# A change to a kernel

A Trainium2 kernel in raw Bass. Each change is traced through the code before it is run; then its result is given, and at the end why.

## The inputs

From the reference program:

~~~python
D_MODEL = 1024
BATCH = 1
SEQ = 256
DEPTH = 1
MEM_LEN = 256
HEAD_DIM = 64
LRU_WIDTH = D_MODEL // 2
LRU_BLOCKS = 8
LRU_BLOCK_W = LRU_WIDTH // LRU_BLOCKS
CONV_W = 4
LRU_C = 8.0
MOBA_HEADS = 4
MOBA_WIDTH = MOBA_HEADS * HEAD_DIM
MOBA_BLOCK = 256
MOBA_TOPK = 3
Q_CHUNK = 128
MEM_HEADS = 4
MEM_WIDTH = MEM_HEADS * HEAD_DIM
MIX_WIDTH = LRU_WIDTH + MOBA_WIDTH + MEM_WIDTH
IN_WIDTH = 2 * LRU_WIDTH + 3 * MOBA_WIDTH + MEM_WIDTH
D_FF = ((8 * D_MODEL // 3 + 127) // 128) * 128
NORM_EPS = 1e-6
DEPTH_2 = 2
CHUNK = 64
Q_BLOCK = 128
EPS = 1e-6
MAX_OFFSET = 4096
HG_HEADS = 4
HG_DK = 128
HG_DV = 128
HG_WIDTH = HG_HEADS * HG_DV
MLA_HEADS = 8
MLA_NOPE = 64
MLA_ROPE = 32
MLA_V = 64
MLA_Q_LORA = 384
MLA_KV_LORA = 256
MLA_DQK = MLA_NOPE + MLA_ROPE
MLA_WIDTH = MLA_HEADS * MLA_V
ROPE_BASE = 10000.0
N_EXPERTS = 16
N_GROUPS = 4
EXPERTS_PER_GROUP = N_EXPERTS // N_GROUPS
TOPK_GROUPS = 1
TOP_K = 2
D_EXPERT = 512
IN_COLS = int(sum(IN_SIZES))
_drawn_inputs = setup_inputs
def setup_inputs(seed=0):
    out = dict(first_inputs(seed))
    for name, value in second_inputs(seed + 1).items():
        if name != "x":
            out[name + "_2"] = value
    return out
def setup_inputs(seed=0):
    import zlib
    import numpy as np
    out = dict(_drawn_inputs(seed))
    spreads = {}
    factors = {'ffn1_norm': 3.167,
     'mix_norm': 4.784,
     'mem_norm': 8.0,
     'lru_a_b': 27.211,
     'lru_x_b': 21.348,
     'moba_q_norm': 6.528,
     'moba_k_norm': 4.124,
     'mem_q_norm': 5.165,
     'mem_k_norm': 8.0,
     'ffn2_norm': 3.191,
     'norm1_g_2': 4.068,
     'hg_lb_logits_2': 4.631,
     'hg_norm_g_2': 29.069,
     'q_norm_g_2': 21.704,
     'kv_norm_g_2': 19.268,
     'final_g_2': 8.724,
     'lru_conv_b': 3.359,
     'norm2_g_2': 8.0,
     'router_bias_2': 8.0}
    for name, (base, spread) in spreads.items():
        noise = np.random.default_rng([zlib.crc32(name.encode()), seed]).standard_normal(out[name].shape)
        drawn = base * np.exp(spread * noise) if base else spread * noise
        out[name] = __import__('jax').numpy.asarray(drawn.astype(out[name].dtype))
    for name, factor in factors.items():
        out[name] = (out[name] * factor).astype(out[name].dtype)
    return out
~~~

## The kernel

This version passes the check below. Parts that the changes do not touch are left out, as marked.

~~~python
from contextlib import ExitStack
import numpy as np
import concourse.bass as bass
from concourse import mybir
F32 = mybir.dt.float32
F32R = mybir.dt.float32r
I32 = mybir.dt.int32
U8 = mybir.dt.uint8
ALU = mybir.AluOpType
ACT = mybir.ActivationFunctionType
AX = mybir.AxisListType
P = 128
SEQ = 256
T = SEQ // P
D = 1024
# ... lines 16 to 27 left out
NE, NG, EPG, DE = 16, 4, 4, 512
# ... lines 29 to 41 left out
ORDER = ("u0", "d0", "d1", "g0", "g1", "u1")
FIRST = ("u0", "g0", "g1", "u1", "d0", "d1")
HALF, QUART = P // 2, P // 4
WIDE = (3, 6, 9, 12)
NARROW = tuple(p for p in range(1, NE) if p not in WIDE)
QUARTER = (2, 5, 8, 11, 14, 15)
N_HALF = len(NARROW) - len(QUARTER)
# ... lines 49 to 55 left out
def build(nc, a):
    ctx = ExitStack()
    with ctx:
# ... lines 59 to 62 left out
        bank = [ctx.enter_context(nc.psum_tensor(f"bank{i}", [P, 512], F32)) for i in range(8)]
# ... lines 64 to 66 left out
        xn = sb("xn", [P, T, D])
# ... lines 68 to 72 left out
        gbc = sb("gbc", [P, D])
# ... lines 74 to 104 left out
        def view(at, *shape):
            n = int(np.prod(shape))
            assert at + n <= ARENA, (at, shape)
            v = arena[:, at:at + n]
            if len(shape) == 2:
                v = v.rearrange("p (a b) -> p a b", b=shape[1])
            if len(shape) == 3:
                v = v.rearrange("p (a b c) -> p a b c", b=shape[1], c=shape[2])
            if len(shape) == 4:
                v = v.rearrange("p (a b c d) -> p a b c d", b=shape[1], c=shape[2], d=shape[3])
            return v
# ... lines 116 to 193 left out
        hgate = xn[:, 0, :].rearrange("p (h s) -> p h s", h=HGH)
        vh = xn[:, 1, :].rearrange("p (t c) -> p t c", t=T)
        cb = view(0, NE, SEQ)
        sel = view(4096, NE, P)
        ep = view(6144, HGH * SEQ)
        combT = view(7168, SEQ)[0:NE, :]
        xg = view(0, KC, PICKS)
        xw_quarter = view(5120, KC, QUART)
# ... lines 202 to 207 stand in the diff
        own_rank = view(7442, 1)
        above = view(7456, NE)
        turned_order = view(7472, NE)
        order_i = view(7488, 2, NE).bitcast(I32)
# ... lines 212 to 217 left out
        put = rounded("put", 18432, SEQ)
        ye_half = view(16384, 512)
        ye_quarter = view(16384, SEQ)
# ... lines 221 to 226 left out
        before = view(24096, P)
# ... lines 228 to 236 left out
        def slots_of(e):
            return P if e in WIDE else QUART if e in QUARTER else HALF
# ... lines 239 to 242 left out
        acc = bank[0:4]
# ... lines 244 to 340 left out
        tiles_used = sem("tiles_used")
# ... lines 342 to 346 left out
                return w[:, 0:3 * QL].rearrange("p (k n) -> p k n", k=3)
            if kind in (512, 1024):
                return w.rearrange("p (k n) -> p k n", n=kind)
            return w[:, 0:KC * kind].rearrange("p (k n) -> p k n", k=KC)
# ... lines 351 to 360 stand in the diff
            if e == 1 and kind in FIRST[0:4]:
                return 6 + FIRST.index(kind)
            if kind in ("d0", "d1"):
                return 6 * NE - 2 + ("d0", "d1").index(kind) if e == NE - 1 else 10 + 6 * (e - 1) + ORDER.index(kind)
            return 10 + 6 * (e - 2) + ORDER.index(kind)
        def wide_tile(kind, e):
            return 6 * WIDE.index(e) + FIRST.index(kind)
# ... lines 368 to 387 left out
        def _(sp):
# ... lines 389 to 392 left out
            def load(pos, src, i=0, step=RING):
                if not (isinstance(i, int) and pos < RING):
                    sp.wait_ge(tiles_used, step * i + (pos - RING + 1))
# ... lines 396 to 405 left out
            for entry in stream:
# ... lines 407 to 410 left out
                if len(entry) == 4:
# ... lines 412 to 424 left out
                    def gate_up(p, e, i=0):
                        load(pos + tile_of("g0", p), half(gate, e, 0), i, STEP)
                        load(pos + tile_of("g1", p), half(gate, e, 1), i, STEP)
                        load(pos + tile_of("u1", p), half(up, e, 1), i, STEP)
                    def down_up(p, e, e_before, i=0):
                        load(pos + tile_of("u0", p), half(up, e, 0), i, STEP)
                        load(pos + tile_of("d0", p - 1), down_half(e_before, 0), i, STEP)
                        load(pos + tile_of("d1", p - 1), down_half(e_before, 1), i, STEP)
# ... lines 433 to 465 left out
                def step(i, c, first=False):
                    if pos or not first:
                        load(pos + ffn_pos(n, "gate", c), gate(i, c), i)
                    load(pos + ffn_pos(n, "up", c), up(i, c), i)
                    if not first:
# ... lines 471 to 488 left out
            sp.dma_start(a["out"][0].rearrange("(t p) d -> p t d", p=P), xn[:, :, :]).then_inc(s["out_stored"], 16)
# ... lines 490 to 493 left out
            def link(ins):
                done[0] += 1
                ins.then_inc(s["pool_chain"], 1)
                pool.wait_ge(s["pool_chain"], done[0])
# ... lines 498 to 578 left out
        def _(act):
            A = act.activation
            def used(name):
                pos = place[name[0]] + name[1] if isinstance(name, tuple) else place[name]
                act.wait_ge(tiles_used, pos + 1)
            squares = [0]
            def square(t, half):
                act.wait_ge(s["x"], squares[0] + 1)
# ... lines 587 to 594 left out
            def rows(t):
# ... lines 596 to 598 left out
                A(xn[:, t, c], x[:, t, c], ACT.Copy, scale=stat[:, 4, t:t + 1]).then_inc(s["xn_act"], 1)
# ... lines 600 to 623 left out
            def every_token(l):
                pos0 = place[f"moe.{l}"]
                def step(e, i=0):
                    act.wait_ge(tiles_used, RING * i + (pos0 + tile_of("g1", e) + 1))
# ... lines 628 to 654 left out
            def split(name, after=None, halves=(0, 1)):
# ... lines 656 to 658 left out
                for half in halves:
                    c = slice(half * TILE // 2, (half + 1) * TILE // 2)
                    A(mix_hi(name)[:, c], ring[:, pos % RING, c], ACT.Copy).then_inc(s["mix_hi"], 1)
            def ffn_begin(name, halves=(0, 1)):
                pos = place[name]
                act.wait_ge(ring_full[pos % RING], 16 * (pos // RING + 1))
                for half in halves:
                    c = slice(half * TILE // 2, (half + 1) * TILE // 2)
                    A(w_hi[:, 0, c], ring[:, pos % RING, c], ACT.Copy).then_inc(s["w_hi"], 1)
            def ffn(name, n, base, between=None):
                pos0 = place[name]
                def split(i, q):
                    act.wait_ge(ring_full[(pos0 + q) % RING], 16 * i + 16 * ((pos0 + q) // RING + 1))
                    if q >= 2:
                        act.wait_ge(tiles_used, RING * i + (pos0 + q - 1))
                    for half in range(2):
                        c = slice(half * TILE // 2, (half + 1) * TILE // 2)
                        A(w_hi[:, q % 2, c], ring[:, (pos0 + q) % RING, c], ACT.Copy).then_inc(s["w_hi"], 1)
                def silu(i, c):
                    p = c % 2
                    act.wait_ge(tiles_used, RING * i + (pos0 + ffn_pos(n, "gate", c) + 1))
# ... lines 680 to 682 left out
                def hidden(i, c):
                    act.wait_ge(s["product"], 2 * i + (base + c + 1))
# ... lines 685 to 704 left out
            def sparse(l):
                pos0 = place[f"moe.{l}"]
                def consumed(kind, e, i=0):
                    act.wait_ge(tiles_used, STEP * i + (pos0 + tile_of(kind, e) + 1))
                def hi(kind, e, i=0):
                    at, j = pos0 + tile_of(kind, e), wide_tile(kind, e)
# ... lines 711 to 713 left out
                    else:
                        act.wait_ge(tiles_used, STEP * i + (pos0 + tile_of(FIRST[j % 6 + 3], e) + 1 - STEP))
                    for half in range(2):
                        c = slice(half * TILE // 2, (half + 1) * TILE // 2)
# ... lines 718 to 722 left out
                def window(e, i=0):
                    off = act.value_load(order_i[0:1, 1, bass.ds(TURN * i + e, 1)], min_val=0, max_val=T * SEQ)
                    act.wait_ge(s["w_psum"], TURN * i + (NE * l + e))
                    if e in WIDE:
                        A(pick_own, pick[:, :, bass.ds(off, P)].bitcast(F32), ACT.Copy).then_inc(s["pick_own"], 1)
                        A(xw_parts[0][:, :, :], xg[:, :, bass.ds(off, P)], ACT.Copy)
                        A(xw_wide, xg[:, :, bass.ds(off, P)], ACT.Copy).then_inc(s["wide_in"], 1)
                    else:
# ... lines 731 to 734 left out
                        A(input_of(e), xg[:, :, bass.ds(off, n)], ACT.Copy).then_inc(s["narrow_in"], 1)
                def silu(e, i=0):
                    n = 4 * slots_of(e)
                    consumed("g1", e, i)
                    if e:
                        act.wait_ge(s["m_prod"], TURN * i + (NE * l + e))
                    A(small_a[:, 0, 0:n], bank[4][:, 0:n], ACT.Silu).then_inc(s["m_silu"], 1)
                def hid_high(e, i=0):
                    act.wait_ge(s["m_hidT"], TURN * i + (NE * l + e + 1))
                    if e in WIDE:
                        A(hidT_hi, bank[4][:, :], ACT.Copy).then_inc(s["m_hid_hi"], 1)
                    else:
                        A(hidT_quarter if e in QUARTER else hidT_half, bank[4][:, 0:4 * slots_of(e)], ACT.Copy).then_inc(s["m_hid_hi"], 1)
                def ye_high(e, i=0):
                    consumed("d1", e, i)
                    if e:
                        act.wait_ge(s["scattered"], TURN * i + (NE * l + e))
                    if e in WIDE:
                        for half in range(2):
                            ins = A(ye_parts[:, 0, half * 512:(half + 1) * 512], bank[6 + half][:, :], ACT.Copy)
                    elif e in QUARTER:
                        ins = A(ye_quarter, bank[6][:, 0:SEQ], ACT.Copy)
                    else:
                        ins = A(ye_half, bank[6][:, :], ACT.Copy)
                    ins.then_inc(s["ye_hi"], 1)
                def pos_copies(b):
                    for n in range(4):
                        act.wait_ge(s["pos_bc"], 8 * l + 4 * b + n + 1)
                        A(pos_bc[:, 8 * b + 2 * n:8 * b + 2 * n + 2, :], two[n], ACT.Copy).then_inc(s["pos_out"], 1)
                def wide(e, i=0):
                    hi("g0", e, i)
                    ye_high(e - 1, i)
# ... lines 767 to 772 left out
                def half_behind_wide(e, i=0):
                    hi("d1", e - 1, i)
                    ye_high(e - 1, i)
# ... lines 776 to 778 left out
                def quarter(e, i=0):
                    ye_high(e - 1, i)
# ... lines 781 to 783 left out
                    if e + 1 in WIDE:
                        hi("u0", e + 1, i)
                    hid_high(e, i)
                for k in (0, 2, 4, 6):
                    expert_input(k)
# ... lines 789 to 798 stand in the diff
                with act.Fori(0, (NE - 4) // TURN) as i:
                    quarter(2, i)
                    wide(3, i)
# ... lines 802 to 808 stand in the diff
                    ins = A(dst[:, r, :], src(r), ACT.Exp, bias=stat[:, 4, r:r + 1], scale=scale,
                            accum_out=stat[:, 5, r:r + 1])
                return ins
            def gain(name, off=0):
                return lambda k: col(name, off + k)
# ... lines 814 to 821 left out
            roots = iter(range(1, 100))
            act.wait_ge(s["x_in"], 16)
            A(xn[:, 0, :], x[:, 0, :], ACT.Square, scale=D ** -0.5, accum_out=stat[:, 0, 0:1]).then_inc(s["sq"], 4)
            root_of(0, next(roots))
            rows(0)
            root_of(1, next(roots))
            rows(1)
            mem_root = next(roots)
# ... lines 830 to 867 left out
            root(next(roots))
# ... lines 869 to 911 left out
            for l in range(LAYERS):
# ... lines 913 to 959 left out
                root(next(roots))
# ... lines 961 to 1045 left out
                with act.Else():
                    every_token(l)
                    if l < LAYERS - 1:
                        for name, n in SLOT_COUNTS["act"]:
                            act.sem_inc(s[name], n)
            norm()
        @block.tensor
        def _(pe):
# ... lines 1054 to 1057 left out
            QUARTERS = ((0, 0), (0, 1), (1, 0), (1, 1))
            turns = [0]
            def turn(ks=range(KC), by_row=False):
# ... lines 1061 to 1065 left out
                for t, k in order:
                    pe.wait_ge(s["xn"], T * (turns[0] - 1) + t + 1 + (turns[0] > 1))
# ... lines 1068 to 1074 left out
            def turn_memory():
                pe.wait_ge(s["xn"], 1)
# ... lines 1077 to 1087 left out
            def by_feature(name, out, x_lo, turned=None):
# ... lines 1089 to 1093 left out
                for j, k in order:
                    if turned is not None and j == 0 and k % 2 == 0:
                        pe.wait_ge(s["hT_lo"], 4 * turned + k // 2 + 1)
                    for m, (wp, hp) in enumerate(PARTS):
                        ins = mm(out[:, j * SEQ:(j + 1) * SEQ], w[wp][:, k, j * P:(j + 1) * P], h_parts[hp][:, k, :],
                                 start=k == 0 and m == 0 and (turned is None or j == 0), stop=k == KC - 1 and m == 2,
                                 skip_group_check=turned is not None)
                ins.then_inc(tiles_used, 1)
            def by_token(name, out, x_lo):
# ... lines 1103 to 1109 left out
                ins.then_inc(tiles_used, 1)
            def rows_parts(name, l_parts, out, start, stop, half_done=None, by_quarter=False):
                w = (ring_tile(mix_hi(name).unsqueeze(1), 0, 1024), ring_tile(w_lo, place[name], 1024))
                pe.wait_ge(s["mix_lo"], split_no[name] + 1)
                if by_quarter:
# ... lines 1115 to 1122 left out
                    ins.then_inc(tiles_used, 1)
# ... lines 1124 to 1133 left out
                ins.then_inc(tiles_used, 1)
            def mem_product(name, out):
# ... lines 1136 to 1144 left out
                ins.then_inc(tiles_used, 1)
            def rows_product(pos, lhs, out, start, stop, i=0, by_quarter=False):
# ... lines 1147 to 1155 left out
                ins.then_inc(tiles_used, 1)
            def every_token(l):
                pos0 = place[f"moe.{l}"]
                def rows(kind, e, out, kh, i=0):
# ... lines 1160 to 1167 left out
                    ins.then_inc(tiles_used, 1)
                def down(e, i=0, first=False, last=False):
                    pe.wait_ge(s[f"full_dve.{l}"], 2 * i + (2 * e + 4))
                    h = small_b[:, :, :].rearrange("p a (b s) -> p (a b) s", b=2)
                    for kh, kind in enumerate(("d0", "d1")):
                        rows_product(pos0 + tile_of(kind, e), h[:, 2 * kh:2 * kh + 2, :], acc, first and kh == 0, last and kh == 1, i)
# ... lines 1174 to 1179 left out
                down(0, first=True)
# ... lines 1181 to 1187 left out
                down(NE - 1, last=True)
            def ffn(name, n, base, turned):
                pos0 = place[name]
                h_parts = (hT_hi, hT_lo)
                hid_parts = (hid_hi, hid_lo)
                def parts(i, q, kind):
                    pe.wait_ge(s["w_lo"], RING * i + (3 * base + q + 1))
                    return ring_tile(w_hi, q, kind), ring_tile(w_lo, pos0 + q, kind)
                def first(i, c, early=False):
# ... lines 1197 to 1199 left out
                    for b, kind in enumerate(("gate", "up")):
# ... lines 1201 to 1204 left out
                        for jj, k in order:
                            if early and b == 0 and jj == 0 and k % 2 == 0:
                                pe.wait_ge(s["hT_lo"], 4 * turned + k // 2 + 1)
                            for m, (wp, hp) in enumerate(PARTS):
                                ins = mm(bank[4 + 2 * p + b][:, jj * SEQ:(jj + 1) * SEQ], w[wp][:, k, jj * P:(jj + 1) * P],
                                         h_parts[hp][:, k, :], start=k == 0 and m == 0 and not (early and jj),
                                         stop=k == KC - 1 and m == 2, skip_group_check=early)
                        ins.then_inc(tiles_used, 1)
                def second(i, c, start=False, stop=False):
                    pe.wait_ge(s["hidden"], 2 * i + (base + c + 1))
                    w = parts(i, 3 * n - 1 if stop else 3 * c + 4, 1024)
                    for t, half in QUARTERS:
                        for kk in range(2):
                            for m, (hp, wp) in enumerate(PARTS):
                                h = hid_parts[hp][:, c % 2, kk * SEQ + t * P:kk * SEQ + (t + 1) * P]
                                ins = mm(acc[2 * t + half][:, :], h, w[wp][:, kk, half * 512:(half + 1) * 512],
                                         start=start and kk == 0 and m == 0, stop=stop and kk == 1 and m == 2)
                        if stop and (t, half) != QUARTERS[-1]:
                            ins.then_inc(s["acc_quarter"], 1)
                    ins.then_inc(tiles_used, 1)
                first(0, 0, early=True)
                j0, turns = loop_shape(n)
                for c in range(1, j0):
                    first(0, c)
                    second(0, c - 1, start=c == 1)
                with pe.Fori(0, turns) as i:
                    for c in (j0, j0 + 1):
                        first(i, c)
# ... lines 1233 to 1239 left out
            def sparse(l):
                pos0 = place[f"moe.{l}"]
                W6 = 6 * len(WIDE)
# ... lines 1243 to 1251 left out
                def parts(kind, e, n, i):
                    j = wide_tile(kind, e)
                    pe.wait_ge(s["moe_lo"], 6 * i + (W6 * l + j + 1))
                    return ring_tile(moe_hi, j, n), ring_tile(w_lo, pos0 + tile_of(kind, e), n)
                def whole(kind, e, n, i):
                    at = pos0 + tile_of(kind, e)
                    pe.wait_ge(ring_full[at % RING], 16 * TURN * i + 16 * (at // RING + 1))
                    return ring_tile(ring, at, n)
                def rows(kind, e, out, kh, i=0):
                    if e not in WIDE:
                        if e:
                            pe.wait_ge(s["narrow_in"], 2 * i + (len(NARROW) * l + NARROW.index(e) + 1))
# ... lines 1264 to 1272 left out
                        ins.then_inc(tiles_used, 1)
                        return
                    pe.wait_ge(s["wide_lo"], i + (len(WIDE) * l + WIDE.index(e) + 1))
# ... lines 1276 to 1280 left out
                    ins.then_inc(tiles_used, 1)
                def weights(e, i=0):
                    if e:
                        pe.wait_ge(s["pick_own"], TURN * i + ((NE - 1) * l + e))
                        if e - 1 in WIDE:
                            pe.wait_ge(s["m_hid_lo"], i + (len(WIDE) * l + WIDE.index(e - 1) + 1))
                        else:
                            pe.wait_ge(s["m_hid_hi"], TURN * i + (NE * l + e))
# ... lines 1289 to 1296 left out
                def down(e, i=0):
                    pe.wait_ge(s["m_hid_hi"], TURN * i + (NE * l + e + 1))
                    if e not in WIDE:
                        if e in QUARTER:
                            for kh, kind in enumerate(("d0", "d1")):
                                w = whole(kind, e, 1024, i)
                                for kk in range(2):
                                    for c in range(4):
                                        ins = mm(bank[6][c * QUART:(c + 1) * QUART, 0:SEQ],
                                                 hidT_quarter[:, (2 * kh + kk) * QUART:(2 * kh + kk + 1) * QUART],
                                                 w[:, kk, c * SEQ:(c + 1) * SEQ], start=kh == 0 and kk == 0, stop=kh == 1 and kk == 1)
                                ins.then_inc(tiles_used, 1)
                            return
                        h = hidT_half.rearrange("p (j s) -> p j s", j=2)
                        for kh, kind in enumerate(("d0", "d1")):
# ... lines 1312 to 1316 left out
                            ins.then_inc(tiles_used, 1)
                        return
                    pe.wait_ge(s["m_hid_lo"], i + (len(WIDE) * l + WIDE.index(e) + 1))
                    h = [z.rearrange("p (k s) -> p k s", k=4) for z in (hidT_hi, hidT_lo)]
                    for kh, kind in enumerate(("d0", "d1")):
# ... lines 1322 to 1327 left out
                        ins.then_inc(tiles_used, 1)
                def scatter(e, i=0, first=False, last=False):
                    pe.wait_ge(s["put"], TURN * i + (NE * l + e + 1))
                    pe.wait_ge(s["ye_hi"], TURN * i + (NE * l + e + 1))
                    if e in WIDE:
                        pe.wait_ge(s["ye_lo"], i + (len(WIDE) * l + WIDE.index(e) + 1))
                    if e in QUARTER:
                        for n in range(2):
                            for t in range(T):
# ... lines 1337 to 1344 stand in the diff
                                pe.wait_ge(s["put_round"], i + (len(QUARTER) * l + QUARTER.index(e) + 1))
                        ins.then_inc(s["scattered"], 1)
                        return
                    for t in range(T):
                        if e in WIDE:
                            for hl in range(2):
                                for half in range(2):
                                    ins = mm(acc[2 * t + half][:, :], put[:, t * P:(t + 1) * P], ye_parts[:, hl, half * 512:(half + 1) * 512],
                                             start=first and hl == 0, stop=last and hl == 1)
                        else:
                            for c in range(2):
                                ins = mm(acc[2 * t + c][:, :], put_narrow[c * HALF:(c + 1) * HALF, t * P:(t + 1) * P],
                                         ye_half[c * HALF:(c + 1) * HALF, :], start=first, stop=last)
                    ins.then_inc(s["scattered"], 1)
                def turn_hidden(e, i=0):
                    pe.wait_ge(s["m_prod"], TURN * i + (NE * l + e + 1))
                    for j in range(slots_of(e) // QUART):
                        ins = tr(bank[4][:, j * P:(j + 1) * P], hid[:, j * P:(j + 1) * P], ident[:, :])
                    ins.then_inc(s["m_hidT"], 1)
                def spread(b):
                    for n in range(4):
                        if b:
                            pe.wait_ge(s["pos_out"], 8 * l + n + 1)
                        for ee in range(2):
                            ins = mm(bank[n][:, ee * SEQ:(ee + 1) * SEQ], sel_r[0:NE, 8 * b + 2 * n + ee, :], posT[0:NE, :],
                                     start=True, stop=True)
                        ins.then_inc(s["pos_bc"], 1)
                def gate_up(e, i=0):
                    pe.wait_ge(s["w_slot"], TURN * i + (NE * l + e + 1))
# ... lines 1374 to 1385 stand in the diff
                weights(0)
                pe.wait_ge(s["xg_act"], (KC // 2) * (l + 1))
                order_rows(l, bank[6])
                pe.wait_ge(s["xg_dve"], (KC // 2) * l + 1)
                rows("u0", 0, bank[5], 0)
                gate_up(0)
                pe.wait_ge(s["routed"], 3 * l + 2)
                for t in range(T):
# ... lines 1394 to 1409 stand in the diff
                pe.wait_ge(s["pos_out"], 8 * l + 8)
                scatter(0, first=True)
                turn_hidden(1)
                with pe.Fori(0, (NE - 4) // TURN) as i:
# ... lines 1414 to 1422 stand in the diff
                pe.wait_ge(s["ada_sum"], ADA_OPS * (l + 1))
                for n, (row, half) in enumerate((4 * q + r, half) for q in range(3) for half in range(2) for r in range(4)):
                    g = 32 * (row % 4)
                    m = 2 * row + half
                    ins = mm(out[g:g + 32, half * FB:(half + 1) * FB], row_pick[:, 12 - row:44 - row], ada_cols(m),
                             start=n < 4, stop=n >= 16, skip_group_check=True)
# ... lines 1429 to 1455 left out
            pe.wait_ge(s["product"], n1)
# ... lines 1457 to 1486 left out
            rows_ = xn[:, :, :].rearrange("p t d -> p (t d)")
# ... lines 1488 to 1541 left out
            for l in range(LAYERS):
# ... lines 1543 to 1572 left out
                for n in range(2):
# ... lines 1574 to 1580 left out
                    ins.then_inc(tiles_used, 1)
# ... lines 1582 to 1725 left out
                pe.wait_ge(s["gbc"], 2 * l + 2)
                twice = member[:, 0:NE].unsqueeze(1).broadcast_to([P, 2, NE])
                mm(bank[1][:, NE:3 * NE].rearrange("p (a e) -> p a e", a=2), ones[:, :], twice, start=True, stop=False,
                   skip_group_check=True)
                mm(bank[1][:, 0:2 * NE], before, member, start=False, stop=False, skip_group_check=True)
                mm(bank[1][:, 2 * NE:3 * NE], ones[:, :], member[:, NE:2 * NE], start=False, stop=True, skip_group_check=True)\
                    .then_inc(s["counts"], 1)
# ... lines 1733 to 1738 left out
                with pe.Else():
# ... lines 1740 to 1751 left out
                    pe.sem_inc(s["acc_quarter"], 4)
                    if l < LAYERS - 1:
                        for name, n in SLOT_COUNTS["pe"]:
                            pe.sem_inc(s[name], n)
        @block.vector
        def _(v):
            done = [0]
            def link(ins):
                done[0] += 1
                ins.then_inc(s["dve_chain"], 1)
                v.wait_ge(s["dve_chain"], done[0])
            ts, tt, stt, cp = v.tensor_scalar, v.tensor_tensor, v.scalar_tensor_tensor, v.tensor_copy
            M, AD = ALU.mult, ALU.add
            def used(name):
                v.wait_ge(tiles_used, place[name] + 1)
            roots = [0]
            def inverse_root(n, width, meanwhile=None):
# ... lines 1769 to 1772 left out
                v.wait_ge(s["root"], roots[0])
# ... lines 1774 to 1778 left out
            squares = [0]
# ... lines 1780 to 1782 left out
            def mean_square(t):
                squares[0] += 1
                roots[0] += 1
                v.wait_ge(s["sq"], 2 * squares[0])
                stt(stat[:, 2, t:t + 1], stat[:, 0, t:t + 1], EPS, stat[:, 1, t:t + 1], AD, AD).then_inc(s["ms"], 1)
            def scale_of(t):
                ms, root, inv, fix = [stat[:, n, t:t + 1] for n in (2, 3, 4, 6)]
                v.wait_ge(s["root"], roots[0])
# ... lines 1791 to 1797 left out
                ts(xn[:, t, c], x[:, t, c], inv, None, M).then_inc(s["xn"], 1)
# ... lines 1799 to 1823 left out
            def every_token(l):
                pos0 = place[f"moe.{l}"]
                def step(e, i=0):
                    v.wait_ge(s[f"full_act.{l}"], i + (e + 2))
                    v.wait_ge(tiles_used, RING * i + (pos0 + tile_of("u1", e) + 1))
# ... lines 1829 to 1838 left out
                v.wait_ge(tiles_used, pos0 + 6 * NE)
# ... lines 1840 to 1857 left out
            def split(name):
                pos, j = place[name], split_no[name]
                for half in range(2):
                    v.wait_ge(s["mix_hi"], 2 * j + half + 1)
                    c = slice(half * TILE // 2, (half + 1) * TILE // 2)
                    ins = tt(w_lo[:, pos % RING, c], ring[:, pos % RING, c], mix_hi(name)[:, c].bitcast(F32), ALU.subtract)
                ins.then_inc(s["mix_lo"], 1)
            def ffn_begin(name, base):
                slot = place[name] % RING
                for half in range(2):
                    v.wait_ge(s["w_hi"], 6 * base + half + 1)
                    c = slice(half * TILE // 2, (half + 1) * TILE // 2)
                    ins = tt(w_lo[:, slot, c], ring[:, slot, c], w_hi[:, 0, c].bitcast(F32), ALU.subtract)
                ins.then_inc(s["w_lo"], 1)
            def ffn(name, n, base, between=()):
                pos0 = place[name]
                def split(i, q):
                    for half in range(2):
                        v.wait_ge(s["w_hi"], 2 * RING * i + (2 * (3 * base + q) + half + 1))
                        c = slice(half * TILE // 2, (half + 1) * TILE // 2)
                        slot = (pos0 + q) % RING
                        ins = tt(w_lo[:, slot, c], ring[:, slot, c], w_hi[:, q % 2, c].bitcast(F32), ALU.subtract)
                    ins.then_inc(s["w_lo"], 1)
                def product(i, c):
                    p = c % 2
                    v.wait_ge(s["silu"], 2 * i + (base + c + 1))
                    v.wait_ge(tiles_used, RING * i + (pos0 + ffn_pos(n, "up", c) + 1))
                    tt(small_a[:, p, :], small_a[:, p, :], bank[5 + 2 * p][:, :], M).then_inc(s["product"], 1)
# ... lines 1886 to 1907 left out
                def step(i, c, meanwhile=lambda n: None):
# ... lines 1909 to 1911 left out
                    product(i, c - 1)
# ... lines 1913 to 1930 left out
                product(0, n - 1)
# ... lines 1932 to 1934 left out
            def sparse(l):
                pos0 = place[f"moe.{l}"]
                def lo(kind, e, i=0):
                    slot, j = (pos0 + tile_of(kind, e)) % RING, wide_tile(kind, e)
                    for half in range(2):
                        v.wait_ge(s["moe_hi"], 12 * i + (12 * len(WIDE) * l + 2 * j + half + 1))
                        c = slice(half * TILE // 2, (half + 1) * TILE // 2)
# ... lines 1942 to 1947 left out
                def wide_input(e, i=0):
                    v.wait_ge(s["wide_in"], i + (len(WIDE) * l + WIDE.index(e) + 1))
                    tt(xw_parts[1][:, :, :], xw_wide, xw_parts[0][:, :, :].bitcast(F32), ALU.subtract).then_inc(s["wide_lo"], 1)
                def weights(e, i=0):
                    v.wait_ge(s["w_psum"], TURN * i + (NE * l + e + 1))
                    cp(w_slot, bank[4][:, 0:1]).then_inc(s["w_slot"], 1)
                def product(e, i=0):
                    n = 4 * slots_of(e)
                    v.wait_ge(s["w_slot"], TURN * i + (NE * l + e + 1))
                    v.wait_ge(s["m_silu"], TURN * i + (NE * l + e + 1))
                    v.wait_ge(tiles_used, STEP * i + (pos0 + tile_of("u1", e) + 1))
                    stt(hid[:, 0:n], small_a[:, 0, 0:n], w_slot, bank[5][:, 0:n], M, M).then_inc(s["m_prod"], 1)
                def hid_low(e, i=0):
                    v.wait_ge(s["m_hid_hi"], TURN * i + (NE * l + e + 1))
                    tt(hidT_lo, bank[4][:, :], hidT_hi.bitcast(F32), ALU.subtract).then_inc(s["m_hid_lo"], 1)
                def puts(e, i=0):
                    if e:
                        v.wait_ge(s["scattered"], TURN * i + (NE * l + e))
                    else:
                        v.wait_ge(s["pos_out"], 8 * l + 8)
                    out, slots = (put[:, :], slot_col) if e in WIDE else (put_narrow, quarter_col if e in QUARTER else half_col)
                    ts(out, pos_bc[:, bass.ds(TURN * i + e, 1), :], slots, None, ALU.is_equal).then_inc(s["put"], 1)
                def ye_low(e, i=0):
                    v.wait_ge(s["ye_hi"], TURN * i + (NE * l + e + 1))
                    for half in range(2):
                        c = slice(half * 512, (half + 1) * 512)
                        ins = tt(ye_parts[:, 1, c], bank[6 + half][:, :], ye_parts[:, 0, c].bitcast(F32), ALU.subtract)
                    ins.then_inc(s["ye_lo"], 1)
                def wide(e, i=0):
# ... lines 1977 to 1981 left out
                    product(e, i)
                    lo("d0", e, i)
                    hid_low(e, i)
                def half_behind_wide(e, i=0):
                    weights(e, i)
                    lo("d1", e - 1, i)
                    puts(e - 1, i)
                    ye_low(e - 1, i)
                    product(e, i)
                def quarter(e, i=0):
                    weights(e, i)
                    puts(e - 1, i)
                    if e + 1 in WIDE:
                        wide_input(e + 1, i)
                    product(e, i)
                    if e + 1 in WIDE:
                        lo("u0", e + 1, i)
                for k in (1, 3, 5, 7):
                    expert_input(k)
                weights(0)
# ... lines 2002 to 2016 stand in the diff
                    half_behind_wide(4, i)
# ... lines 2018 to 2023 stand in the diff
                v.wait_ge(s["acc_quarter"], quarters[0])
            def add_to_x(scale, whole_done, out=acc):
                for t, half in ((0, 0), (0, 1), (1, 0), (1, 1)):
                    if t and half:
                        mean_square(0)
                        whole_done()
                    else:
                        quarter_done()
                    xs = x[:, t, half * 512:(half + 1) * 512]
                    stt(xs, out[2 * t + half][:, :], scale, xs, M, AD).then_inc(s["x"], 1)
            def add_gated_to_x(whole_done):
                for t, half in ((0, 0), (0, 1), (1, 0), (1, 1)):
                    if t and half:
                        mean_square(0)
                        whole_done()
                    else:
                        quarter_done()
                    c = slice(half * 512, (half + 1) * 512)
                    link(tt(xn[:, t, c], acc[2 * t + half][:, :], gbc[:, c], M))
                    tt(x[:, t, c], x[:, t, c], xn[:, t, c], AD).then_inc(s["x"], 1)
# ... lines 2044 to 2054 left out
            def gate_copy(run, scale, src):
                v.wait_ge(s["gate_bc"], run)
                for half in range(2):
                    ins = ts(gbc[:, half * 512:(half + 1) * 512], src[half][:, :], scale, None, M)
                ins.then_inc(s["gbc"], 1)
# ... lines 2060 to 2062 left out
            def rope_angles():
                v.wait_ge(s["patterns"], 2)
                v.wait_ge(s["small_loads"], SMALL_IN)
                link(cp(stat[:, 7, 0:T], pos_i[:, :]))
# ... lines 2067 to 2073 left out
                for n, quarter in ((0, 0.25), (1, 0.0)):
                    link(ts(rope_t[:, 2], rope_t[:, 1], 1 / two_pi, quarter, M, AD))
                    link(cp(rope_t[:, 3].bitcast(I32), rope_t[:, 2]))
                    link(cp(rope_t[:, 2], rope_t[:, 3].bitcast(I32)))
# ... lines 2078 to 2082 left out
                cp(stat[:, 6, 0:1], stat[:, 7, 0:1]).then_inc(s["small_in"], 1)
# ... lines 2084 to 2093 left out
            link(v.tensor_tensor_reduce(xn[:, 1, :], x[:, 1, :], x[:, 1, :], 1.0 / D, 0.0, M, AD, stat[:, 0, 1:2]))
            mean_square(0)
# ... lines 2096 to 2098 left out
            cp(pcol[:, :, :].rearrange("p a b -> p (a b)"), bank[0][:, 0:2 * P])
            cp(abcol[:, :, :].rearrange("p a b -> p (a b)"), bank[1][:, 0:LAYERS * 48]).then_inc(s["pcol"], 1)
            v.wait_ge(s["pcol"], 1)
            turn_parts(1, 0, gain("ffn1"))
            def memory_rows():
                v.wait_ge(s["mem_in"], 16)
                normalise(memx, memn).then_inc(s["xn"], 1)
            n1 = DFF // FB
            ffn("ffn1", n1, 0, (memory_rows,))
            add_to_x(0.5, lambda: v.wait_ge(tiles_used, place["ffn1"] + 3 * n1))
# ... lines 2109 to 2111 left out
            cp(qk4[:, 3, :], bank[1][:, :]).then_inc(s["qk_in"], 1)
# ... lines 2113 to 2165 left out
            cp(qk4[:, 0, :], bank[7][:, :])
            used("w_in5")
            cp(qk4[:, 1, :], bank[1][:, :])
            used("w_in7")
            cp(qk4[:, 2, :], bank[3][:, :]).then_inc(s["qk_in"], 1)
            v.wait_ge(s["qk_in"], 2)
            rows_ = xn[:, :, :].rearrange("p t d -> p (t d)")
# ... lines 2173 to 2238 left out
            add_to_x(0.5, lambda: v.wait_ge(tiles_used, place["ffn2"] + 3 * n1))
            scale = DK ** -0.5
            v.wait_ge(s["patterns"], 2)
            for l in range(LAYERS):
# ... lines 2243 to 2395 left out
                cp(attT[:, 2], bank[4][:, :].rearrange("p (h c) -> p h c", h=HGH)).then_inc(s["level_added"], 1)
                v.wait_ge(s["mla_pT"], 3 * l + 3)
                for b in range(2):
                    ins = cp(pT_second[:, 4 + 2 * b:6 + 2 * b], T_BANK[b][:, :].rearrange("p (h a c) -> p h a c", h=2, a=T))
# ... lines 2400 to 2433 left out
                for t in range(T):
                    for half_ in range(2):
                        c = slice(half_ * 512, half_ * 512 + 512)
                        ins = stt(xn[:, t, c], G[:, t, 1, c], 1.0, bank[4 + 2 * t + half_][:, :], AD, M)
                link(ins)
                split(f"w_out1.{l}")
                for t in range(T):
# ... lines 2441 to 2444 left out
                    for half_ in range(2):
                        c = slice(half_ * 512, half_ * 512 + 512)
                        ins = stt(merged[:, t, c], G[:, t, 0, c], 1.0, acc[2 * t + half_][:, :], AD, M)
                    link(ins)
                    tt(merged[:, t, :], merged[:, t, :], xn[:, t, :], AD).then_inc(s["merged"], 1)
# ... lines 2450 to 2458 left out
                cp(modp.rearrange("p a (h k) -> p a h k", k=4), bank[6][:, 0:16].rearrange("p (k a h) -> p a h k", k=4, a=2))
                gate_diag(l, 40)
                split(f"w_out3.{l}")
                v.wait_ge(s["gbc"], 2 * l + 1)
                add_gated_to_x(lambda: used(f"w_out3.{l}"))
                both_scales()
                v.wait_ge(s["xn"], 2 * (5 + 2 * l) + 1)
                v.wait_ge(s["xn_act"], 2 * (5 + 2 * l))
                cp(as_rows(xn_parts[0][:, :, :]), by_row(xn[:, :, :])).then_inc(s["xn_hi"], 1)
# ... lines 2468 to 2470 left out
                cp(small_a[:, 0, 0:SEQ], bank[3][:, 0:SEQ]).then_inc(s["logit_rows"], 1)
# ... lines 2472 to 2509 left out
                v.wait_ge(s["counts"], run)
# ... lines 2511 to 2515 left out
                tt(rt[:, 5, 8:9], most[:, len(WIDE):len(WIDE) + 1], count[:, 0:1], ALU.max)
                ts(rt[:, 5, 16:16 + NE - 1], count[:, 1:NE], float(QUART), None, ALU.is_gt)
# ... lines 2518 to 2521 left out
                link(stt(rt[:, 5, 11:12], rt[:, 5, 10:11], float(len(WIDE) + N_HALF), rt[:, 5, 9:10], ALU.is_le, M))
# ... lines 2523 to 2541 left out
                def order_row(src):
                    v.wait_ge(s["pos_turned"], 3 * l + 1)
                    cp(order_i[0:1, :, :].rearrange("p a e -> p (a e)"), src[0:1, 0:2 * NE]).then_inc(s["order"], 1)
                v.wait_ge(s["fits"], run)
# ... lines 2546 to 2552 stand in the diff
                    cp(combT[:, :], bank[2][0:NE, 0:SEQ]).then_inc(s[f"full_dve.{l}"], 1)
                    v.wait_ge(s[f"full_pe.{l}"], 2)
                    for n in range(4, 8):
                        ins = cp(cb[:, 2 * n:2 * n + 2, :].rearrange("p a b -> p (a b)"), bank[n][:, :])
                    ins.then_inc(s[f"full_dve.{l}"], 1)
                    v.wait_ge(s[f"full_dve.{l}"], 2)
                    v.wait_ge(s["xn_lo"], run)
                    v.wait_ge(s[f"full_act.{l}"], 1)
                    every_token(l)
# ... lines 2562 to 2568 stand in the diff
            v.wait_ge(s["small_loads"], SMALL_IN + 16)
            tt(xn[:, :, :], xn[:, :, :], fin.unsqueeze(1).broadcast_to([P, T, D]), M).then_inc(s["out_ready"], 1)
_INS = ["x", "mem", "ffn1_norm", "ffn1_w_in", "ffn1_w_out", "mix_norm", "mem_norm", "w_in", "lru_conv_w", "lru_conv_b",
        "lru_a_w", "lru_a_b", "lru_x_w", "lru_x_b", "lru_lambda", "moba_q_norm", "moba_k_norm", "mem_w_kv",
        "mem_q_norm", "mem_k_norm", "w_out", "ffn2_norm", "ffn2_w_in", "ffn2_w_out", "c_2", "positions_2", "ada_w_2",
# ... lines 2574 to 2588 left out
~~~

## The check

Each version is built for the chip and then run in the instruction-level simulator with its race detector on. The run must end, and the outputs must be finite and agree with the reference within bounds. A version can fail by a data race, a semaphore race, a deadlock, NaN or inf, wrong values, a read of memory that it has not written, or a refusal by the build. The simulator fills memory that was never written with NaN and refuses most reads of bytes that still belong to an earlier tile.

## Change 1, to the kernel above

~~~diff
--- before.py
+++ after.py
@@ -202,6 +202,7 @@
         xw_half = view(5632, KC, HALF)
         xw_last = view(5632, KC, QUART)
         xw_wide = view(6144, KC, P)
+        gate_quarter = view(7808, SEQ)
         key = view(7424, NE)
         own_key = view(7440, 1)
         own_off = view(7441, 1)
@@ -351,10 +352,10 @@
         MIX_STEP = dict(lru_xb=1, qkn=2, qk_dve=3, mem_pT_out=4, lru_m2=5, mix_lru=6)
         SLOT_COUNTS = dict(
             act=(("xg_act", KC // 2), ("moe_hi", 12 * len(WIDE)), ("pick_own", NE - 1),
-                 ("wide_in", len(WIDE)), ("narrow_in", len(NARROW)), ("m_silu", NE), ("m_hid_hi", NE), ("ye_hi", NE), ("pos_out", NE // 2)),
+                 ("wide_in", len(WIDE)), ("narrow_in", len(NARROW)), ("m_silu", NE), ("m_hid_hi", NE), ("ye_hi", NE - 1), ("pos_out", NE // 2)),
             pe=(("gathered", KC), ("pos_turned", 2), ("pos_bc", NE // 2), ("w_psum", NE), ("m_hidT", NE), ("scattered", NE), ("put_round", len(QUARTER))),
             v=(("xg_dve", KC // 2), ("moe_lo", 6 * len(WIDE)), ("wide_lo", len(WIDE)), ("posT", 4), ("w_slot", NE),
-               ("m_prod", NE), ("m_hid_lo", len(WIDE)), ("put", NE), ("ye_lo", len(WIDE))))
+               ("m_prod", NE), ("m_hid_lo", len(WIDE)), ("put", NE), ("ye_lo", len(WIDE)), ("ye_hi", 1), ("acc_out", 1)))
         def tile_of(kind, e):
             if e == 0:
                 return FIRST.index(kind)
@@ -789,10 +790,10 @@
                 act.wait_ge(s["order"], l + 1)
                 window(1)
                 silu(0)
+                pos_copies(0)
                 hid_high(0)
+                pos_copies(1)
                 ye_high(0)
-                pos_copies(0)
-                pos_copies(1)
                 window(2)
                 silu(1)
                 hid_high(1)
@@ -802,7 +803,6 @@
                     half_behind_wide(4, i)
                 quarter(14)
                 quarter(15)
-                ye_high(15)
             def softmax_exp(event, run, src, dst, rows_, scale):
                 act.wait_ge(s[event], run)
                 for r in rows_:
@@ -1337,8 +1337,9 @@
                                 for half in range(2):
                                     c = 2 * half + n
                                     ins = mm(acc[2 * t + half][:, n * SEQ:(n + 1) * SEQ], put_narrow[c * QUART:(c + 1) * QUART, t * P:(t + 1) * P],
-                                             ye_quarter[c * QUART:(c + 1) * QUART, :], start=first, stop=last and n == 1)
-                                    if last and n == 1 and (t, half) != QUARTERS[-1]:
+                                             ye_quarter[c * QUART:(c + 1) * QUART, :], start=first, stop=last and n == 1,
+                                             skip_group_check=first)
+                                    if first and n == 1 and (t, half) != QUARTERS[-1]:
                                         ins.then_inc(s["acc_quarter"], 1)
                             if n == 0:
                                 ins.then_inc(s["put_round"], 1)
@@ -1374,12 +1375,12 @@
                     rows("g0", e, bank[4], 0, i)
                     rows("g1", e, bank[4], 1, i)
                     rows("u1", e, bank[5], 1, i)
-                def expert(e, i=0):
+                def expert(e, i=0, last=False):
                     rows("u0", e, bank[5], 0, i)
                     weights(e, i)
                     down(e - 1, i)
                     gate_up(e, i)
-                    scatter(e - 1, i)
+                    scatter(e - 1, i, last=last)
                     turn_hidden(e, i)
                 gather()
                 pe.wait_ge(s["xg_act"], (KC // 2) * l + 1)
@@ -1394,16 +1395,16 @@
                     tr(bank[0][0:NE, t * P:(t + 1) * P], slot_no[:, t * NE:(t + 1) * NE], ident[:, :])
                     ins = tr(bank[0][0:NE, SEQ + t * P:SEQ + (t + 1) * P], rt[:, 15, t * NE:(t + 1) * NE], ident[:, :])
                 ins.then_inc(s["pos_turned"], 1)
-                turn_hidden(0)
                 pe.wait_ge(s["posT"], 4 * l + 3)
                 for t in range(T):
                     ins = mm(bank[7][:, t * NE:(t + 1) * NE], combT_sparse[:, t * P:(t + 1) * P], turned_order[0:NE, :],
                              start=True, stop=True)
                 ins.then_inc(s["pos_turned"], 1)
+                spread(0)
+                turn_hidden(0)
+                spread(1)
                 down(0)
-                spread(0)
                 rows("u0", 1, bank[5], 0)
-                spread(1)
                 pe.wait_ge(s["posT"], 4 * (l + 1))
                 weights(1)
                 gate_up(1)
@@ -1414,9 +1415,10 @@
                     for e in (2, 3, 4):
                         expert(e, i)
                 expert(14)
-                expert(15)
+                expert(15, last=True)
                 down(NE - 1)
-                scatter(NE - 1, last=True)
+                pe.wait_ge(s["acc_out"], l + 1)
+                scatter(NE - 1, first=True, last=True)
                 pe.wait_ge(s["scattered"], NE * (l + 1))
                 pe.sem_inc(s["acc_quarter"], 1)
             def ada_sums(l, out):
@@ -2002,15 +2004,17 @@
                 order_row(bank[6])
                 v.wait_ge(s["routed"], 3 * l + 3)
                 cp(sel_r[0:NE, :, :], turned_order[0:NE, :].unsqueeze(2).broadcast_to([NE, NE, P])).then_inc(s["posT"], 1)
-                product(0)
                 v.wait_ge(s["pos_turned"], 3 * l + 2)
                 cp(posT[0:NE, :], bank[0][0:NE, 0:SEQ]).then_inc(s["posT"], 1)
                 cp(combT_sparse, bank[0][0:NE, SEQ:2 * SEQ]).then_inc(s["posT"], 1)
                 v.wait_ge(s["pos_turned"], 3 * l + 3)
                 cp(comb.rearrange("p t e -> p (t e)"), bank[7][:, 0:T * NE]).then_inc(s["posT"], 1)
+                product(0)
                 weights(1)
                 puts(0)
                 product(1)
+                for c in range(4):
+                    cp(gate_quarter[c * QUART:(c + 1) * QUART, :], gbc[c * QUART:(c + 1) * QUART, c * SEQ:(c + 1) * SEQ])
                 with v.Fori(0, (NE - 4) // TURN) as i:
                     quarter(2, i)
                     wide(3, i)
@@ -2018,6 +2022,15 @@
                 quarter(14)
                 quarter(15)
                 puts(NE - 1)
+                for t in range(T):
+                    for half in range(2):
+                        c = slice(half * 512, (half + 1) * 512)
+                        ins = tt(xn[:, t, c], acc[2 * t + half][:, :], gbc[:, c], M)
+                ins.then_inc(s["acc_out"], 1)
+                v.wait_ge(s["acc_out"], l + 1)
+                link(tt(x[:, :, :], x[:, :, :], xn[:, :, :], AD))
+                v.wait_ge(tiles_used, pos0 + tile_of("d1", NE - 1) + 1)
+                tt(ye_quarter, bank[6][:, 0:SEQ], gate_quarter, M).then_inc(s["ye_hi"], 1)
             quarters = [0]
             def quarter_done():
                 quarters[0] += 1
@@ -2546,7 +2559,10 @@
                 fits_ = v.value_load(fits[0:1, 0:1], min_val=0, max_val=1)
                 with v.If(fits_):
                     sparse(l)
+                    counts = quarters[0], squares[0], roots[0]
+                    add_to_x(1.0, quarter_done)
                 with v.Else():
+                    quarters[0], squares[0], roots[0] = counts
                     order_row(bank[3])
                     cp(sel[0:NE, :, :], turned_order[0:NE, :].unsqueeze(2).broadcast_to([NE, NE, P]))
                     v.wait_ge(s[f"full_pe.{l}"], 1)
@@ -2562,7 +2578,7 @@
                     if l < LAYERS - 1:
                         for name, n in SLOT_COUNTS["v"]:
                             v.sem_inc(s[name], n)
-                add_gated_to_x(quarter_done)
+                    add_gated_to_x(quarter_done)
             both_scales()
             v.wait_ge(s["xn"], 17)
             v.wait_ge(s["xn_act"], 16)
~~~

### Trace

1. The diff, hunk by hunk.
 - `gate_quarter = view(7808, SEQ)`: arena columns 7808 to 8063.
 - `SLOT_COUNTS`: `ye_hi` becomes 15 on act plus 1 on v, and `acc_out` 1 is added on v.
 - ACT: `pos_copies(0)` and `pos_copies(1)` move around `hid_high(0)`; `ye_high(15)` is removed.
 - PE `scatter`, quarter branch: `skip_group_check=first`, and `acc_quarter` increments under `first`.
 - PE `expert`: a `last` argument passed to `scatter(e - 1)`.
 - PE prologue: `spread(0)`, `turn_hidden(0)`, `spread(1)`, `down(0)`.
 - PE tail: a wait on `acc_out`, then `scatter(15, first=True, last=True)`.
 - DVE prologue: `product(0)` later, plus four copies into `gate_quarter`.
 - DVE tail: `acc * gbc` into `xn`, `x += xn` through `link`, then `bank[6] * gate_quarter` into `ye_quarter`.
 - DVE `If`: `add_to_x(1.0, quarter_done)` and saved `counts`; `Else` restores them and now holds `add_gated_to_x`.

2. `gate_quarter` placement. `xw_wide` spans 6144 to 7167, `combT` 7168 to 7423, and `order_i` ends at 7519. Lines 212 to 217 are left out, so nothing is claimed about names there. `gbc` comes from `gate_copy` on DVE, and PE's wait for `gbc` at `2 * l + 2` precedes the counts that lead into this branch. The copies keep partitions 32c to 32c+31 on both sides. Later DVE waits on DVE increments, such as `w_slot` in `product(2)`, order these copies before the tail read.

3. Does the new prologue order close a cycle? Take l = 0.
 - PE reaches `spread(0)` after `posT` 3, which DVE gives from `sel_r`, `posT` and `combT_sparse` without needing `product(0)`.
 - `spread(0)` fills banks 0 to 3. ACT has passed `silu(0)` and copies them.
 - DVE runs `product(0)` after `pos_turned` 3, issued by PE before `spread(0)`. `m_prod` 1 releases `turn_hidden(0)`, and `m_hidT` 1 releases `hid_high(0)`.
 - `spread(1)` waits for `pos_out` 1 to 4, already given. `pos_copies(1)` then brings `pos_out` to 8.
 - `rows("u0", 1, bank[5], 0)` follows `turn_hidden(0)`, whose `m_prod` wait covers DVE's read of bank 5.
 No cycle is found. Bank 0 is safe for `spread(0)` too, since `posT` 3 says both copies out of it are done.

4. Middle trip. `expert(2)` to `expert(13)` pass `last=False`, so `scatter` is unchanged inside the loop. `first` is False there, so `skip_group_check` is False as well.

5. Tail on PE. `expert(15, last=True)` calls `scatter(14, last=True)`: no start, stop on n = 1, no `acc_quarter` increment, `scattered` 15. `down(15)` writes bank 6; ACT's `ye_high(14)` read was already waited for through `ye_hi` 15. PE then waits for `acc_out` 1.
 DVE's `puts(15)` waits for `scattered` 15, so its reads of banks 0 to 3 follow scatter 14. PE is at most in banks 4 and 6 meanwhile, so no bank is shared.

6. Can `start=True` in both rounds lose round 0? For bank `2t+half`, n = 0 writes columns 0 to 255 and n = 1 columns 256 to 511. The Trainium skill's page on PSUM says `first_mm` clears bits, not data, over the 2 KiB bank. Each region gets exactly one matmul, so no sum depends on those bits. The two rounds come from different row tiles, and the `put_round` wait still separates them. The arithmetic stands.

7. `ye_quarter` for expert 15. The DVE write follows `scattered` 15, so scatter 14 has read the old bytes. The wait `pos0 + 95 + 1` covers `d1` of expert 15. One input is PSUM and one is SBUF, and the output is in SBUF. Partition group c of bank 6 holds feature columns 256c onward, matching `gate_quarter`. `ye_hi` reaches 16 as 15 from ACT and 1 from DVE; DVE's increment follows PE's wait for 15, so no wait can be met by the wrong one.
 Where `s` gets its names is left out, so `acc_out` is not judged.

8. `acc_quarter`: three increments at n = 1 and one `sem_inc` make 4, matching four `quarter_done` calls. `counts` saves `quarters`, `squares` and `roots`, so both branches leave those equal. `s["x"]` rises by 4 in either branch.

9. Which other Python counter moves inside the branches? `link` does `done[0] += 1`, increments `dve_chain` by 1 and waits for `done[0]`. Let it be D before the `If`.
 - Sparse branch, traced first: `link(tt(x[:, :, :], x[:, :, :], xn[:, :, :], AD))` makes it D+1. `add_to_x` has no `link`.
 - `Else` branch: `quarters[0], squares[0], roots[0] = counts` leaves `done[0]` alone. `add_gated_to_x` calls `link` once per quarter, giving D+2 to D+5.
 Previously those four links stood after both branches and ran whichever was taken.

10. Does anything level `dve_chain`? The v list in `SLOT_COUNTS` has no such name, and the sparse branch adds no `sem_inc`. Lines 1942 to 1947, 1977 to 1981 and parts of `every_token` are left out, but they are untouched and balanced in the passing version.
 - Sparse taken at run time: the semaphore is D+1 on leaving. The next `link` raises it to D+2 and waits for D+6 at least. Such calls are printed in the next trip of the layer loop, for example the `link(ins)` after the `G[:, t, 1, c]` products. DVE stops there with only its own increments able to help.
 - `Else` taken: its first link raises the semaphore to D+1 and waits for D+2, stopping at once.
 Either run-time choice ends in an unsatisfiable wait.

11. Could an earlier fault come first? The prologue, banks and `ye_hi` closed in steps 3 to 7. The open items, arena neighbours and the semaphore's declaration, rest on unseen lines. The certain fault is the `dve_chain` count: DVE should wait for a value four too high after layer 0's sparse branch, while the other engines come to wait on DVE. The forecast is a hang.

Verdict before the run: it deadlocks (chance of passing: 5 in 100).

### Result

The version deadlocked.

~~~text
DeadlockException: Deadlock detected!
simulate(): machine quiescent with 35 timeline(s) still parked — deadlock:
  core 0 I-1200: parked on SemWait { wait: SyncWait { sync_type: semaphore, id: 113, ant_name: Some("x"), wait_mode: sem_ge_imm, wait_value: Some(24), wait_reg: None }, receive_overhead_ns: 35 }
  core 0 I-12099: parked on SemWait { wait: SyncWait { sync_type: semaphore, id: 255, ant_name: Some("dve_chain"), wait_mode: sem_ge_imm, wait_value: Some(193), wait_reg: None }, receive_overhead_ns: 7 }
[cut]
~~~

## Trying a fix

Steps 9 and 10 found this: the `dve_chain` wait for 193 matches the unequal `link` counts across `If` and `Else`, while the parked wait for `x` at 24 likely follows from the stopped DVE. The message is cut. Both branches must start at D and leave D+4.

~~~diff
--- before.py
+++ after.py
@@ -2559,9 +2559,12 @@
                 fits_ = v.value_load(fits[0:1, 0:1], min_val=0, max_val=1)
                 with v.If(fits_):
+                    chain = done[0]
                     sparse(l)
+                    v.sem_inc(s["dve_chain"], 3)
                     counts = quarters[0], squares[0], roots[0]
                     add_to_x(1.0, quarter_done)
                 with v.Else():
                     quarters[0], squares[0], roots[0] = counts
+                    done[0] = chain
                     order_row(bank[3])
                     cp(sel[0:NE, :, :], turned_order[0:NE, :].unsqueeze(2).broadcast_to([NE, NE, P]))
~~~

Sparse now leaves D+1 plus 3, and `Else` restarts at D and adds four links, so later waits match either way. The added increments follow the wait inside the sparse link, so no earlier wait can be met by them. The remaining risks are a fault in layer 1 or the final values that the deadlock hid, such as an arena neighbour of `gate_quarter`, and an unseen `link` within a branch. Chance of passing: 82 in 100.

The patched version passed the check.

The pass shows that no chain wait went unmet on the path that ran; a side of the `If` that did not run is unproven, and the patched version was not run on a chip. The patch cures the fault and gives up no overlap. "Both branches must start at D and leave D+4" is too strong: the sides must leave equal totals, and D+4 is this patch's choice. That neither branch hides another `link` was a guess at left-out lines.

## Why change 1 failed

The rule comes from the code: `link` raises one Python count, `done[0] += 1`, for both branches as they are traced, while the chain semaphore rises only in the branch that runs. Before the change, `add_gated_to_x(quarter_done)` stood after both branches, so its links ran whichever was taken.

A chip would hang too: the Trainium skill's page on debugging hangs names unsatisfiable semaphore waits as a cause.

The trace in hindsight. The forecast before the change was run was right, and by the real cause. Steps 9 and 10 decided it, and their arithmetic recounts correctly for both branches.

Step 3 says of `pos_out` 1 to 4 "already given". `turn_hidden(0)` does not wait for `pos_out`, so PE may reach `spread(1)` sooner and wait; `pos_copies(0)` needs only `pos_bc` from `spread(0)`, so no cycle follows.

Step 10's "balanced in the passing version" rests on left-out lines. Open doubts were the arena neighbours of `gate_quarter` and the declaration of `acc_out`. The failing build ran, so the name exists, and the patched version passed with the same placement.

To carry over. When instructions move into one or both sides of a runtime branch, count every Python-side semaphore counter that they advance, helpers such as `link` included, and check that each side raises the semaphore by the amount the later waits assume, and that the waits inside each side count from the value the semaphore has when that side is entered.
